# A change to a kernel

A Trainium2 kernel in raw Bass. Each change is traced through the code before it is run; then its result is given, and at the end why.

## The inputs

From the reference program:

~~~python
D_MODEL = 1024
BATCH = 1
SEQ = 256
DEPTH = 2
PLE_DIM = 256
MLA_HEADS = 8
MLA_NOPE = 64
MLA_ROPE = 32
MLA_V = 64
MLA_QK = MLA_NOPE + MLA_ROPE
MLA_Q_LORA = 384
MLA_KV_LORA = 128
ROPE_THETA = 10000.0
Q_BLOCK = 128
FNET_GROUPS = 4
GQA_Q_HEADS = 8
GQA_KV_HEADS = 2
GQA_GROUP = GQA_Q_HEADS // GQA_KV_HEADS
GQA_HEAD_DIM = 64
WINDOW = 128
WIN_BLOCK = 128
FFN_DIM = -(-8 * D_MODEL // (3 * 256)) * 256
RMS_EPS = 1e-6
IN_SPLITS = (MLA_Q_LORA, MLA_KV_LORA, MLA_ROPE,
             GQA_Q_HEADS * GQA_HEAD_DIM, GQA_KV_HEADS * GQA_HEAD_DIM, GQA_KV_HEADS * GQA_HEAD_DIM,
             D_MODEL, D_MODEL, D_MODEL)
IN_COLS = sum(IN_SPLITS)
N_HEADS = 16
HEAD_DIM = 64
ATTN_DIM = N_HEADS * HEAD_DIM
ROT_DIM = HEAD_DIM // 4
ROPE_THETA_2 = 500000.0
D_FF = 2816
FFN_RESIDUAL_WEIGHT = 0.5
N_A_LAYERS = DEPTH // 2
N_B_LAYERS = DEPTH - N_A_LAYERS
DILATION_PAIRS = ((128, 1), (512, 4), (2048, 16))
MOBA_BLOCK = 256
MOBA_TOPK = 3
MOBA_Q_CHUNK = 32
def setup_inputs(seed=0):
    out = dict(first_inputs(seed))
    for name, value in second_inputs(seed + 1).items():
        if name != "x":
            out[name + "_2"] = value
    return out
def setup_inputs(seed=0):
    import zlib
    import numpy as np
    out = dict(_drawn_inputs(seed))
    spreads = {}
    factors = {'mla_q_norm': 3.635,
     'gqa_sink': 5.743,
     'ffn1_norm_2': 8.0,
     'mix_norm_2': 8.0,
     'ffn2_norm_2': 8.0,
     'kv_norm_2': 8.0,
     'final_norm_2': 2.727}
    for name, (base, spread) in spreads.items():
        noise = np.random.default_rng([zlib.crc32(name.encode()), seed]).standard_normal(out[name].shape)
        drawn = base * np.exp(spread * noise) if base else spread * noise
        out[name] = __import__('jax').numpy.asarray(drawn.astype(out[name].dtype))
    for name, factor in factors.items():
        out[name] = (out[name] * factor).astype(out[name].dtype)
    return out
~~~

## The kernel

This version passes the check below. Parts that the changes do not touch are left out, as marked.

~~~python
import math
from collections import namedtuple
from contextlib import ExitStack
import numpy as np
import concourse.bass as bass
from concourse import mybir
P = 128
S = 256
T = S // P
D = 1024
DT = D // P
DEPTH = 2
# ... lines 13 to 15 left out
NOPE, ROPE, VD = 64, 32, 64
QK = NOPE + ROPE
# ... lines 18 to 21 left out
FGROUPS = 4
# ... lines 23 to 30 left out
NCH = FFN // CH
H2, HD2, ROT = 16, 64, 16
THETA2 = 500000.0
WINDOWS = ((128, 1), (512, 4), (2048, 16))
SLOTS = 3
UW = 2048
# ... lines 37 to 56 left out
HF_Z, HF_UQ, HF_UKV, HF_F, HF_GB, HF_BB, HF_GA, HF_BA, HF_GC, HF_BC, HF_OUT, HF_PROJ, HF_DOWN, HF_PG = (
# ... lines 58 to 86 left out
PER_LAYER = dict(
    landed=32 * UNITS1 // SLOTS, hi=UNITS1, lo=UNITS1,
    half_done=len(HALF1), turn_done=len(TURN1), score_done=2 * H1, gu_done=2 * NCH, pair_done=H1,
    half_hi=3 * FGROUPS, mirror_hi=FGROUPS, mirror_lo=FGROUPS, turn_hi=TURN_HI1.count("1"), pair_hi=H1,
    squared=14, inverse=14, gain_in=48, aux_in=32, silu=2 * T + COLUMNS,
    inner_hi=COLUMNS, inner_lo=COLUMNS, times=2 * COLUMNS, low_half=2 * COLUMNS, spread=T,
    h_ready=6, c_ready=2, x_ready=6, e_ready=2, merged=2,
# ... lines 94 to 96 left out
for _c, (_one, _) in CLASSES.items():
# ... lines 98 to 122 left out
    for units, hf in ((4, HF_GA), (2, HF_BA), (4, HF_GC), (2, HF_BC),
                      (4, HF_OUT), (1, HF_PROJ)):
# ... lines 125 to 136 left out
    def __init__(self, before=None, amid=None, rest=None, seam=False, rows_first=False):
        self.before = before or (lambda t, kt: None)
# ... lines 139 to 144 left out
class Place:
# ... lines 146 to 148 left out
    def at(self, name, n):
        key = {"landed": "landed", "gain_in": "gain_in"}.get(name.rstrip("0123456789"), name)
        per = PER_LAYER[key]
        if self.layer is None:
            v = DEPTH * per + n
        elif n >= 0:
            v = self.layer * per + n
        else:
            assert DEPTH == 2
            v = self.layer * (per + n)
        if self.chunk is not None:
            v = v + self.chunk * PER_CHUNK[key]
        return v if key in BY_DMA else v + BASE
    def read(self, cls, k):
        one, two = CLASSES[cls]
        if self.layer is None and k >= 0:
            return two[k], f"{cls}_read_{two[k]}", two[: k + 1].count(two[k])
        if k >= 0:
            return one[k], f"{cls}_read_{one[k]}", one[: k + 1].count(one[k])
        e = one[len(one) + k]
        return e, f"{cls}_read_{e}", one[: len(one) + k + 1].count(e) - one.count(e)
# ... lines 170 to 180 left out
def two_blocks(nc, A, out):
    ctx = ExitStack()
    with ctx:
# ... lines 184 to 188 left out
        raw = sb("raw", [P, SLOTS, UW])
        whi = sb("whi", [P, SLOTS, UW], F32R)
        wlo = sb("wlo", [P, SLOTS, UW], F32R)
        xs = sb("xs", [P, T, D])
        h = sb("h", [P, T * D])
        both = sb("act", [P, DT, 2, S], F32R)
        act_hi, act_lo = both[:, :, 0, :], both[:, :, 1, :]
        gains = sb("gains", [P, 2, D])
# ... lines 197 to 205 left out
        mask = sb("mask", [P, T, S])
# ... lines 207 to 249 left out
        with block2:
# ... lines 251 to 257 left out
            o2_hi = b2("o2_hi", [P, DT, S], F32R)
            o2_lo = b2("o2_lo", [P, DT, S], F32R)
        ps = ctx.enter_context(nc.psum_tensor("ps", [P, 8, 512], F32))
        hq = h[:, 0:T * H1 * QK].rearrange("p (t h c) -> p t h c", t=T, h=H1)
        ht = h[:, :].rearrange("p (t n) -> p t n", t=T)
# ... lines 263 to 272 left out
        def sem(name):
            if name not in sems:
                sems[name] = ctx.enter_context(nc.semaphore(name))
            return sems[name]
        counted = [sem(name) for name in PER_LAYER if name not in BY_DMA]
        landed = [sem(f"landed{s}") for s in range(SLOTS)]
        s_in = {n: sem(f"in_{n}") for n in ("x0", "x1", "gain", "pos", "const", "mask", "out", "out_r")}
        s_setup = sem("setup")
        s_setup_g = sem("setup_g")
        s_parts = sem("parts")
# ... lines 283 to 288 stand in the diff
        s_end_result = sem("end_result")
        blk = ctx.enter_context(nc.Block())
        def u_view(buf, u, kts, cols):
            return buf[:, u % SLOTS, 0:kts * cols].rearrange("p (k n) -> p k n", k=kts)
        def unit_words(u):
# ... lines 294 to 298 left out
            return {U_UKV: 1024, U_DFT: 2 * 3 * FCOLS}.get(u, UW)
        @blk.sync
        def _(sp):
            w = Place()
            def load(u, parts):
                sp.wait_ge(sem("lo"), w.at("lo", u - SLOTS + 1))
                assert len(parts) == 2
                for dst, src in parts:
                    sp.dma_start(dst, src).then_inc(landed[u % SLOTS], 16)
# ... lines 308 to 345 left out
            sp.dma_start(xs[:, 0, :], A["x"][0, 0:P, :]).then_inc(s_in["x0"], 16)
# ... lines 347 to 419 left out
            sp.dma_start(out[0, 0:P, :], ht[:, 0, :]).then_inc(s_in["out"], 16)
            sp.wait_ge(sem("result"), 2)
            sp.dma_start(out[0, P:S, 0:512], ht[:, 1, 0:512]).then_inc(s_in["out"], 16)
# ... lines 423 to 425 left out
        def _(pe):
            w = Place()
            def free_before(cls, k):
                _, name, n = w.read(cls, k - 2)
                pe.wait_ge(sem(name), w.at(name, n))
            def was_read(cls, k):
                _, name, n = w.read(cls, k)
                pe.wait_ge(sem(name), w.at(name, n))
            def unit_there(u):
                pe.wait_ge(sem("lo"), w.at("lo", u + 1))
            def unit_hi_there(u):
                pe.wait_ge(sem("hi"), w.at("hi", u + 1))
# ... lines 438 to 440 left out
            def product(parts, start, stop, weights_lo=None, amid=None, rows_lo=None, rows_first=False):
                def by_lo_weights(last_pass):
                    if weights_lo is not None:
                        weights_lo()
                    for i, (outs, hi, lo, whs, wls) in enumerate(parts):
                        if amid is not None:
                            amid(i)
                        for o, a in zip(outs, wls):
                            last = nc.tensor.matmul(o, hi, a, start=False,
                                                    stop=last_pass and stop and i == len(parts) - 1)
                    return last
                def by_lo_rows(last_pass):
                    if rows_lo is not None:
                        rows_lo()
                    for i, (outs, hi, lo, whs, wls) in enumerate(parts):
                        for o, a in zip(outs, whs):
                            last = nc.tensor.matmul(o, lo, a, start=False,
                                                    stop=last_pass and stop and i == len(parts) - 1)
                    return last
                for i, (outs, hi, lo, whs, wls) in enumerate(parts):
                    for o, a in zip(outs, whs):
                        nc.tensor.matmul(o, hi, a, start=start and i == 0, stop=False)
                if rows_first:
                    by_lo_rows(False)
                    return by_lo_weights(True)
                by_lo_weights(False)
                return by_lo_rows(True)
# ... lines 468 to 478 left out
            def turn(k, src, n, rows=P, bank=None):
                if bank is None:
                    free_before("turn", k)
                bank = ps[:, 2 + k % 2 if bank is None else bank, :]
                for j in range(n):
                    last = nc.tensor.transpose(bank[0:rows, j * P:(j + 1) * P], src(j), ident[:, :])
                last.then_inc(sem("turn_done"), 1)
            def stay_warm(n):
                for _ in range(n):
                    nc.tensor.transpose(ps[:, 0, 0:P], ident[:, :], ident[:, :])
# ... lines 489 to 494 stand in the diff
                        pe.wait_ge(sem(name), w.at(name, n + t + 1))
                        for g in range(2):
                            turn(k + 2 * t + g, lambda j: src[:, t, (4 * g + j) * P:(4 * g + j + 1) * P], 4)
                def before(t, kt):
                    if kt == 0:
                        turn_tile(t)
                    if kt % 4 == 0:
                        turn_hi_there(k + 2 * t + kt // 4)
                def amid(t, kt):
                    if kt == ahead:
                        turn_tile(1)
# ... lines 506 to 511 stand in the diff
                    for t in range(T):
                        for j in range(j0, min(j0 + 2, units)):
                            if j == 0:
                                free_before("half", hf + t)
                            if late and (j, t) == (units - 1, T - 1):
                                late()
                            vh, vl = u_view(whi, u + j, 2, D), u_view(wlo, u + j, 2, D)
                            outs = [ps[:, 4 + 2 * t + n, :] for n in range(2)]
                            last = unit_product(u + j, t, 2 * j,
                                                [(outs, hi[:, 2 * j + k, t * P:(t + 1) * P], lo[:, 2 * j + k, t * P:(t + 1) * P],
# ... lines 522 to 524 left out
                            if j == units - 1:
                                last.then_inc(sem("half_done"), 1)
                            elif t == T - 1:
                                last.then_inc(sem("used"), 1)
            def ffn(u, gu, tn, hf, ready, between=None, by_columns=False):
# ... lines 530 to 548 left out
                def spread_scale(t):
                    pe.wait_ge(sem("spread"), w.at("spread", nth * T + t + 1))
# ... lines 551 to 593 left out
                def inner_there(c):
                    pe.wait_ge(sem("inner_lo"), w.at("inner_lo", nth * COLUMNS + c))
# ... lines 596 to 600 left out
                def down_by_columns(u, tn):
                    hi, lo = tail[:, 0], tail[:, 1]
                    vh, vl = u_view(whi, u, 2, D), u_view(wlo, u, 2, D)
                    was_read("turn", tn + 1)
                    for n, done in ((0, s_end_left), (1, sem("half_done"))):
                        cols = slice(n * 512, (n + 1) * 512)
                        product([([ps[:, 6 + n, :]], hi[:, k, P:S], lo[:, k, P:S],
                                  [vh[:, k, cols]], [vl[:, k, cols]]) for k in range(2)],
                                False, True).then_inc(done, 1)
                def down(u, c, tiles=range(T), between=None):
                    unit_there(u)
                    start, stop = c == 0, c == NCH - 1
                    hi, lo = (tail[:, 0], tail[:, 1]) if stop else (hid_hi, hid_lo)
# ... lines 614 to 628 left out
                            last.then_inc(sem("half_done"), 1)
                    if not stop and t == T - 1:
                        last.then_inc(sem("used"), 1)
                nth = gu // (2 * NCH)
                _, diagonal, _ = scale_places(w)
# ... lines 634 to 657 left out
            def head(i, sc, tn, q, k, v, causal):
# ... lines 659 to 679 left out
                pair, odd = sc // 2, sc % 2
# ... lines 681 to 739 left out
            def layer1():
# ... lines 741 to 761 left out
                        last.then_inc(sem("half_done"), 1)
# ... lines 763 to 774 left out
                        last.then_inc(sem("half_done"), 1)
# ... lines 776 to 789 left out
                    last.then_inc(sem("half_done"), 1)
# ... lines 791 to 798 left out
                        last.then_inc(sem("half_done"), 1)
# ... lines 800 to 802 left out
                    pe.wait_ge(sem("half_hi"), w.at("half_hi", 3 * g + T))
# ... lines 804 to 817 left out
                    last.then_inc(sem("half_done"), 1)
# ... lines 819 to 834 left out
                heads = []
# ... lines 836 to 856 left out
                            last.then_inc(sem("half_done"), 1)
# ... lines 858 to 890 left out
                for t in range(T):
# ... lines 892 to 898 left out
                    last.then_inc(sem("half_done"), 1)
# ... lines 900 to 916 left out
            u, gu, tn, hf, hr = 0, 0, 0, 0, 0
# ... lines 918 to 953 left out
            def heads_here(sc):
                nonlocal tn
                heads = []
# ... lines 957 to 962 left out
            def value_block(c, j, t, hi, lo, steps=None):
                unit, half = u + 2 * c + j, hf + 2 * c + t
# ... lines 965 to 975 left out
                if j == 1:
                    last.then_inc(sem("half_done"), 1)
                elif t == T - 1:
                    last.then_inc(sem("used"), 1)
            def output_block(p, pair, tiles=range(T)):
                unit, k = u + p // 2, p % 2
                if 0 in tiles:
                    was_read("pair", pair + p)
                    if k == 0:
                        unit_there(unit)
                vh, vl = u_view(whi, unit, 2, D), u_view(wlo, unit, 2, D)
                for t in tiles:
                    if p == 0:
                        free_before("half", hf + t)
                    last = product([([ps[:, 4 + 2 * t + n, :] for n in range(2)],
                                     o2_hi[:, p, t * P:(t + 1) * P], o2_lo[:, p, t * P:(t + 1) * P],
                                     [vh[:, k, n * 512:(n + 1) * 512] for n in range(2)],
                                     [vl[:, k, n * 512:(n + 1) * 512] for n in range(2)])], p == 0, p == DT - 1)
                    if p == DT - 1:
# ... lines 995 to 1001 stand in the diff
                    for t in range(T):
                        value_block(0, j, t, hi, lo, steps)
                values, uv, uo, ho = hf, u, u + 4, hf + 2 * T
                def value_late(j, t):
                    nonlocal u, hf
                    u, hf = uv, values
                    value_block(1, j, t, hi, lo)
                    u, hf = uo, ho
# ... lines 1010 to 1026 stand in the diff
            wide_here(act_hi, act_lo, ready)
            turn_q, last_q = head_turner("q_ready", 1, q2)
            wide_here(act_hi, act_lo, beside({(0, 4 + e): lambda e=e: turn_q(e) for e in range(4)}))
            turn_k, last_k = head_turner("k_ready", 1, k2)
            heads = heads_here(0)
            def first_score():
                for k in (last_q - 1, last_q, last_k - 1, last_k):
                    was_read("turn", k)
                scores(heads[0], heads[1])
            def beside_values(turner, tile=0):
                steps = {(0, tile, 1 + e): lambda e=e: turner(e) for e in range(2)}
# ... lines 1038 to 1044 stand in the diff
            ready = ffn_here(after)
            turn_k, last_k = head_turner("k_ready", 2, k2)
# ... lines 1047 to 1053 stand in the diff
        def scale_of(w, n):
            c = stat_of(w, n)
            return stat[:, c, 1:2]
        def soft_of(i):
            return [soft[:, n, i % 4, :] for n in range(5)]
        @blk.scalar
# ... lines 1060 to 1066 stand in the diff
                        return
                    act.wait_ge(landed[u % SLOTS], w.at(f"landed{u % SLOTS}", 32 * (u // SLOTS + 1)))
                    if not at_start:
# ... lines 1070 to 1076 stand in the diff
                act.wait_ge(sem("turn_done"), w.at("turn_done", k + 1))
                bank = 2 + k % 2 if bank is None else bank
                nc.scalar.activation(dst, ps[:, bank, 0:n * P].rearrange("p (j c) -> p j c", j=n),
                                     ACT.Copy).then_inc(sem("turn_hi"), 1)
            def turned_copy(k, dst, n=4, rows=P, bank=None):
                act.wait_ge(sem("turn_done"), w.at("turn_done", k + 1))
                bank = 2 + k % 2 if bank is None else bank
                nc.scalar.activation(dst, ps[0:rows, bank, 0:n * P].rearrange("p (j c) -> p j c", j=n),
                                     ACT.Copy).then_inc(sem("turn_read_a"), 1)
            def turned_rows_hi(k, tiles=range(T), dst=act_hi):
# ... lines 1087 to 1089 left out
            def half_there(hf):
                act.wait_ge(sem("half_done"), w.at("half_done", hf + 1))
            def half_bank(hf, banks=1):
                return ps[:, 4 + 2 * (hf % 2):4 + 2 * (hf % 2) + banks, :].rearrange("p b n -> p (b n)")
            def square(n, src, scale=None):
                words = src.shape[-1]
# ... lines 1096 to 1101 left out
            def ffn(gu, tn, norm, between=None):
                nth = gu // (2 * NCH)
                scale_row, _, up_sum = scale_places(w)
# ... lines 1105 to 1108 left out
                def columns_silu(n):
                    act.wait_ge(sem("times"), w.at("times", nth * 2 * COLUMNS + n))
                    nc.scalar.activation(hid[:, :, :], hid[:, :, :], ACT.Silu).then_inc(sem("silu"), 1)
                def columns_hi(n):
                    act.wait_ge(sem("times"), w.at("times", nth * 2 * COLUMNS + n))
                    nc.scalar.activation(hid_hi[:, :, :], hid[:, :, :], ACT.Copy).then_inc(sem("inner_hi"), 1)
                def inner_there(c):
                    act.wait_ge(sem("inner_lo"), w.at("inner_lo", nth * COLUMNS + c))
# ... lines 1117 to 1155 left out
            def exps(i, scale=None, sink_h=None, causal=False):
                _, nm, sm, _, es = soft_of(i)
                if causal:
                    _, name, k = w.read("score", i)
# ... lines 1160 to 1164 left out
                for t in range(T):
                    cols = (t + 1) * P if causal else S
                    src = prob[:, i % PROBS, t, 0:cols] if scale is None else ps[:, i % 2, t * S:t * S + cols]
                    last = nc.scalar.activation(prob[:, i % PROBS, t, 0:cols], src, ACT.Exp, bias=nm[:, t:t + 1],
                                                scale=scale or (-1.0 if causal else 1.0),
                                                accum_out=sm[:, t:t + 1])
                last.then_inc(sem("expd" if scale is None else "score_read_a"), 1)
            def probs_turned(sc, tn, causal):
# ... lines 1173 to 1178 left out
                else:
                    nc.scalar.activation(probT[:, sc % 2, :, :], bank, ACT.Copy).then_inc(sem("turn_read_a"), 1)
            def pair_hi(pair, dst):
                act.wait_ge(sem("pair_done"), w.at("pair_done", pair + 1))
# ... lines 1183 to 1187 left out
            def layer1():
# ... lines 1189 to 1218 left out
                def width_hi(g):
                    for t in range(T):
                        hf = HF_F + 3 * g + t
                        half_there(hf)
                        nc.scalar.activation(fa_hi[:, t, 0:FCOLS], half_bank(hf)[:, 0:FCOLS], ACT.Identity,
                                             scale=scale_of(w, t))\
                            .then_inc(sem("half_hi"), 1)
# ... lines 1226 to 1234 left out
                        .then_inc(sem("half_hi"), 1)
# ... lines 1236 to 1239 left out
                heads = 2 * H1
# ... lines 1241 to 1263 left out
                for s in range(heads + 1):
# ... lines 1265 to 1267 left out
                    if s >= 1 and s % 2 == 0:
                        pair = (s - 1) // 2
# ... lines 1270 to 1295 left out
                def copy_proj(t):
                    half_there(HF_PROJ + t)
                    src = ps[:, 4 * t:4 * t + 2, :].rearrange("p b n -> p (b n)")
                    nc.scalar.activation(gate[:, t, :], src, ACT.Copy).then_inc(sem("half_read_a"), 1)
# ... lines 1300 to 1354 left out
            def first_split(u):
                act.wait_ge(landed[u], 32)
                for words, done_part in ((slice(0, UW // 2), s_first_hi), (slice(UW // 2, UW), sem("hi"))):
                    nc.scalar.activation(whi[:, u, words], raw[:, u, words], ACT.Copy).then_inc(done_part, 1)
                done[0] += 1
            first_split(0)
            act.dma_start(xs[:, 1, :], A["x"][0, P:S, :]).then_inc(s_in["x1"], 16)
# ... lines 1362 to 1367 left out
            with act.Fori(0, DEPTH) as li:
                w.layer = li
                done[0] = SLOTS + 1
                layer1()
                assert done[0] == UNITS1 + SLOTS + 1, done
            w.layer = None
            done[0] = SLOTS + 1
            sq, tn, hf, gu, hv = T, 0, 0, 0, 0
# ... lines 1376 to 1384 stand in the diff
                turned_rows_hi(tn, (1,), dst)
                square_tile(hv - T, 1)
                sq, tn = sq + T, tn + 4
                if again:
                    for t in range(T):
                        square_tile(hv - T, t)
                    sq += T
# ... lines 1392 to 1411 left out
            def copy_values(c, t, norm):
                half_there(hf + 2 * c + t)
                nc.scalar.activation(v2[:, t, c * 512:(c + 1) * 512], half_bank(hf + 2 * c + t), ACT.Identity,
                                     scale=scale_of(w, norm + t)).then_inc(sem("half_read_a"), 1)
# ... lines 1416 to 1423 left out
            def attend(sc, norm):
                nonlocal tn, hf
                copy_values(0, 0, norm)
                exps(sc, causal=True)
                copy_values(0, 1, norm)
                split(1)
# ... lines 1430 to 1442 stand in the diff
                hf += 2 * T
            tn += 4
            ffn_here(square_second)
            next_rows()
            copy_out(q2, sq - T)
            copy_out(k2, sq - T, early=turn_queries)
            tn += 4
# ... lines 1450 to 1456 stand in the diff
            copy_out(k2, shared, between=lambda: turned_rows_hi(tn, (0,)))
            split(1)
            turned_rows_hi(tn, (1,))
            tn += 4
            ffn_here()
            next_rows()
            tn += 4
            copy_out(q2, sq - T)
# ... lines 1465 to 1471 stand in the diff
            for c in range(2):
                cols = slice(c * 512, (c + 1) * 512)
                act.wait_ge(s_end_added, c + 1)
# ... lines 1475 to 1477 left out
                nc.scalar.activation(junk[:, cols], xs[:, 1, cols], ACT.Square, scale=float(D) ** -0.5,
# ... lines 1479 to 1481 left out
            nc.scalar.activation(ht[:, 1, 512:D], ht[:, 1, 512:D], ACT.Copy, scale=scale_of(w, n))\
                .then_inc(s_end_result, 1)
            act.wait_ge(s_end_result, 1)
            act.dma_start(out[0, P:S, 512:D], ht[:, 1, 512:D]).then_inc(s_in["out_r"], 16)
        @blk.vector
        def _(dve):
            w = Place()
            done = [0]
            links = [0]
            def link(ins):
                ins.then_inc(sem("v_link"), 1)
                links[0] += 1
                dve.wait_ge(sem("v_link"), w.at("v_link", links[0]))
            def split(n):
                for _ in range(n):
                    u = done[0]
                    if w.layer is None and u == len(ENDS2):
                        return
                    dve.wait_ge(sem("hi"), w.at("hi", u + 1))
                    words = unit_words(u) if w.layer is not None else UW
                    nc.vector.tensor_tensor(wlo[:, u % SLOTS, 0:words], raw[:, u % SLOTS, 0:words],
                                            whi[:, u % SLOTS, 0:words].bitcast(F32), ALU.subtract)\
                        .then_inc(sem("lo"), 1)
                    done[0] += 1
# ... lines 1506 to 1524 left out
            def half_there(hf):
                dve.wait_ge(sem("half_done"), w.at("half_done", hf + 1))
            def half_bank(hf, banks=1):
                return ps[:, 4 + 2 * (hf % 2):4 + 2 * (hf % 2) + banks, :].rearrange("p b n -> p (b n)")
            def scaled(n, g, dst, src, cols=None):
                dve.wait_ge(sem("inverse"), w.at("inverse", n + 1))
                dve.wait_ge(sem(f"gain_in{g % 2}"), w.at(f"gain_in{g % 2}", 16 * ((g + 1) // 2)))
# ... lines 1532 to 1534 left out
            def gained(g, dst, src):
                dve.wait_ge(sem(f"gain_in{g % 2}"), w.at(f"gain_in{g % 2}", 16 * ((g + 1) // 2)))
# ... lines 1537 to 1539 left out
            def ffn(gu, tn, norm, share, first=None, then=None):
                nth = gu // (2 * NCH)
# ... lines 1542 to 1546 left out
                def silu_there(n):
                    dve.wait_ge(sem("silu"), w.at("silu", nth * (2 * T + COLUMNS) + n))
# ... lines 1549 to 1552 left out
                def add_low(n, dst, g):
                    dve.wait_ge(sem("low_half"), w.at("low_half", nth * 2 * COLUMNS + n))
# ... lines 1555 to 1557 left out
                def gate_columns():
                    add_low(1, hid, 0)
                    rows = scale_row.unsqueeze(1).to_broadcast([P, CH // P, S])
                    nc.vector.tensor_tensor(hid[:, :, :], hid[:, :, :], rows, ALU.mult).then_inc(sem("times"), 1)
# ... lines 1562 to 1566 left out
                def columns_lo():
                    dve.wait_ge(sem("inner_hi"), w.at("inner_hi", nth * COLUMNS + 1))
# ... lines 1569 to 1580 left out
                _, name, k = w.read("turn", tn + 2 * T - 1)
# ... lines 1582 to 1606 left out
            def shifts(i, add=None, scale=1.0, sink_h=None, causal=False):
                mx, nm, _, _, _ = soft_of(i)
                dve.wait_ge(sem("score_done"), w.at("score_done", i + 1))
                if add is None:
                    link(nc.vector.tensor_reduce(mx, ps[:, i % 2, :].rearrange("p (t n) -> p t n", t=T),
                                                 AX.X, ALU.max))
                    nc.vector.tensor_scalar(nm, mx, -scale, None, ALU.mult).then_inc(sem("shift"), 1)
                    return
                if i >= PROBS:
                    dve.wait_ge(sem("turn_done"), w.at("turn_done", turn_of(i - PROBS) + 1))
                nc.vector.memset(nm if sink_h is not None else mx, 0.0)
                if sink_h is None:
                    for t in range(T):
                        cols = (t + 1) * P if causal else S
                        last = nc.vector.tensor_tensor_reduce(
                            out=prob[:, i % PROBS, t, 0:cols], in0=ps[:, i % 2, t * S:t * S + cols],
                            in1=add[:, t, 0:cols], scale=-scale, scalar=3e38, op0=ALU.add, op1=ALU.min,
                            accum_out=nm[:, t:t + 1])
                    last.then_inc(sem("score_read_v"), 1)
                    return
                for t in range(T):
                    cols = (t + 1) * P if causal else S
                    last = nc.vector.tensor_tensor_reduce(
                        out=prob[:, i % PROBS, t, 0:cols], in0=ps[:, i % 2, t * S:t * S + cols],
                        in1=add[:, t, 0:cols], scale=scale, scalar=-3e38, op0=ALU.add, op1=ALU.max,
                        accum_out=mx[:, t:t + 1])
                last.then_inc(sem("score_read_v"), 1)
                _, name, n = w.read("score", i)
                dve.wait_ge(sem(name), w.at(name, n))
                nc.vector.tensor_scalar(nm, mx, sink[:, sink_h:sink_h + 1], -1.0, ALU.max, ALU.mult)\
                    .then_inc(sem("shift"), 1)
            def normalise(i, ready, with_sink=False, causal=False):
                _, _, sm, rs, es = soft_of(i)
# ... lines 1640 to 1652 left out
            def residual(n, g, hf, t):
                scaled(n, g, ht[:, t, :], half_bank(hf, 2)).then_inc(sem("half_read_v"), 1)
                _, name, k = w.read("half", hf)
# ... lines 1656 to 1663 left out
            def add_inverse(n, hf, t):
                _, name, k = w.read("half", hf)
# ... lines 1666 to 1671 left out
                gained(g, ht[:, t, :], xs[:, t, :]).then_inc(sem("h_ready"), 1)
            def layer1():
                nonlocal half_hi
                half_hi = 0
# ... lines 1676 to 1684 left out
                def rotate_keys():
                    r = ROPE // 2
                    shape = [P, T, 1, r]
                    _, name, k = w.read("half", HF_Z + 5)
# ... lines 1689 to 1731 left out
                        dve.wait_ge(sem("half_hi"), w.at("half_hi", half_hi))
# ... lines 1733 to 1739 left out
                    dve.wait_ge(sem("half_hi"), w.at("half_hi", half_hi))
# ... lines 1741 to 1751 left out
                heads = 2 * H1
# ... lines 1753 to 1780 left out
                def times_gate(dst, t, n0, n1, gate_hf, src):
                    _, name, k = w.read("half", gate_hf)
# ... lines 1783 to 1787 left out
                for s in range(heads + 1):
                    head_shifts(s + 1)
                    if s >= 1 and s % 2 == 0:
                        pair = (s - 1) // 2
                        k = pair % (H1 // 2)
                        hi, lo = (co_hi, co_lo) if pair < H1 // 2 else (oc_hi, oc_lo)
# ... lines 1794 to 1799 left out
                def add_branch(t, gate_hf, hf, ready):
                    half_there(hf)
                    times_gate(gate, t, 0, D, gate_hf, half_bank(hf, 2))
                    _, name, k = w.read("half", hf)
# ... lines 1804 to 1841 left out
                def embed(t):
                    _, name, k = w.read("half", HF_PG + t)
# ... lines 1844 to 1851 left out
                def next_row(n, t):
                    dve.wait_ge(sem("v_link"), w.at("v_link", links[0]))
                    inverse_there(n)
                    nc.vector.scalar_tensor_tensor(ht[:, t, :], eg[:, t, :], stat[:, stat_of(w, n), 1:2], xg[:, t, :],
                                                   ALU.mult, ALU.add).then_inc(sem("h_ready"), 1)
# ... lines 1857 to 1884 left out
            half_hi = 0
# ... lines 1886 to 1888 left out
            nc.vector.tensor_tensor(ht[:, 0, :], xs[:, 0, :], gains[:, 0, :], ALU.mult).then_inc(sem("h_ready"), 1)
            turned_rows_lo(TN_MIX, 0)
            for u in range(2):
                for words, there, n in ((slice(0, UW // 2), s_first_hi, u + 1),
                                        (slice(UW // 2, UW), sem("hi"), w.at("hi", u + 1))):
# ... lines 1894 to 1896 left out
                last.then_inc(sem("lo"), 1)
                done[0] += 1
            dve.wait_ge(s_in["x1"], 16)
            nc.vector.tensor_tensor(ht[:, 1, :], xs[:, 1, :], gains[:, 0, :], ALU.mult).then_inc(sem("h_ready"), 1)
            n_parts = [0]
            def parts(ins):
                ins.then_inc(s_parts, 1)
# ... lines 1904 to 1938 left out
            def norm_tile(t, added=None):
                if added is not None:
                    _, name, k = w.read("half", added)
                    dve.wait_ge(sem(name), w.at(name, k))
                gained(n // 2, ht[:, t, :], xs[:, t, :]).then_inc(sem("h_ready"), 1)
            def add_tile(t, scale):
                half_there(hf + t)
                if scale is None:
                    nc.vector.tensor_tensor(xs[:, t, :], xs[:, t, :], half_bank(hf + t, 2), ALU.add)\
                        .then_inc(sem("half_read_v"), 1)
# ... lines 1949 to 1962 stand in the diff
                turned_rows_lo(tn, 0, lo, hi, (1,))
                split(1)
                turned_rows_lo(tn, 1, lo, hi)
                n, tn, hf = n + T, tn + 4, hf + T
            def ffn_here():
                nonlocal tn, gu
                def first_norm():
                    if n // 2 < 7:
                        norm_tile(0, hf)
                ffn(gu, tn, n - T, 0.5, lambda: add_tile(0, 0.5), first_norm)
# ... lines 1973 to 1980 left out
            def attend(sc, mask_n):
                nonlocal tn
                dve.wait_ge(s_in["mask"], 16 * mask_n)
# ... lines 1984 to 1992 stand in the diff
                        pair_lo(sc // 2 + pair, o2_lo[:, pair, :], o2_hi[:, pair, :])
                    if s <= H2 and s % 2:
# ... lines 1995 to 2000 stand in the diff
            add_and_norm(0.5)
            split(8)
            hf += 4 * T
# ... lines 2004 to 2008 left out
            add_and_norm(0.5, o2_lo, o2_hi)
            for t in range(T):
                norm_tile(t)
# ... lines 2012 to 2027 left out
            scaled(n, n // 2, ht[:, 0, :], xs[:, 0, :]).then_inc(sem("result"), 1)
            g = n // 2
            for c, there in ((0, s_end_left), (1, None)):
# ... lines 2031 to 2035 left out
                nc.vector.scalar_tensor_tensor(xs[:, 1, cols], ps[:, 6 + c, :], fold[:, 1:2], xs[:, 1, cols],
                                               ALU.mult, ALU.add).then_inc(s_end_added, 1)
# ... lines 2038 to 2045 left out
        def _(pool):
            w = Place()
            links = [0]
            def link(ins):
                ins.then_inc(sem("g_link"), 1)
# ... lines 2051 to 2058 left out
            def load_gain(row, slot, after=None):
                if after is not None:
                    pool.wait_ge(sem(after[0]), w.at(*after))
                pool.dma_start(gains[:, slot, :], A["gains"][bass.ds(row, 1), :].partition_broadcast(P)
                               .rearrange("p a n -> p (a n)")).then_inc(sem(f"gain_in{slot}"), 16)
            def rotate(src, dst, c, s, n_heads, half, ready):
                tiles = src[0].shape[1]
                words = tiles * n_heads * half
# ... lines 2067 to 2082 left out
            def layer1(li):
# ... lines 2084 to 2099 left out
                halves = (hq[:, :, :, NOPE:NOPE + r], hq[:, :, :, NOPE + r:QK])
# ... lines 2101 to 2145 left out
            words = T * (ROPE // 2)
# ... lines 2147 to 2192 left out
            def rotate_heads(buf, ready, after, n_ready):
                v = buf[:, :, :].rearrange("p t (h c) -> p t h c", h=H2)
                for t in range(T):
                    one = slice(t, t + 1)
                    pool.wait_ge(sem("half_read_a"), w.at("half_read_a", after - T + t + 1))
                    halves = (v[:, one, :, 0:ROT // 2], v[:, one, :, ROT // 2:ROT])
# ... lines 2199 to 2234 left out
    half = ROPE // 2
    freq1 = (np.float32(THETA1) ** (-np.arange(half, dtype=np.float32) / np.float32(half)))
    freq1 = freq1.astype(np.float32).reshape(1, half)
    half = ROT // 2
# ... lines 2239 to 2285 left out
~~~

## The check

Each version is built for the chip and then run in the instruction-level simulator with its race detector on. The run must end, and the outputs must be finite and agree with the reference within bounds. A version can fail by a data race, a semaphore race, a deadlock, NaN or inf, wrong values, a read of memory that it has not written, or a refusal by the build. The simulator fills memory that was never written with NaN and refuses most reads of bytes that still belong to an earlier tile.

## Change 1, to the kernel above

~~~diff
--- before.py
+++ after.py
@@ -283,6 +283,10 @@
         s_ident = sem("ident_ready")
         s_first_hi = sem("first_hi")
         s_end_left = sem("end_left")
+        s_half_out = sem("half_out")
+        s_half_added = sem("half_added")
+        s_half_row = sem("half_row")
+        s_half_hi = sem("half_hi")
         s_end_added = sem("end_added")
         s_end_squared = sem("end_squared")
         s_end_gained = sem("end_gained")
@@ -489,6 +493,9 @@
             def rows(k, name, n, src=None, ahead=AHEAD_TWO, first_turned=False, rows_first=False):
                 src = ht if src is None else src
                 turned = [first_turned, False]
+                def turn_half(g):
+                    turned[0] = True
+                    turn(k + g, lambda j: src[:, 0, (4 * g + j) * P:(4 * g + j + 1) * P], 4)
                 def turn_tile(t):
                     if not turned[t]:
                         turned[t] = True
@@ -506,6 +513,7 @@
                 def rest(t, kt):
                     if kt % 4 == 0:
                         was_read("turn", k + 2 * t + kt // 4)
+                turn_tile.half = turn_half
                 return Ready(before, amid, rest, True, rows_first), turn_tile
             def wide_job(u, units, hf, hi, lo, ready=None, late=None):
                 for j0 in range(0, units, 2):
@@ -995,7 +1003,14 @@
                         last.then_inc(sem("half_done"), 1)
                     elif (k, t) == (1, T - 1):
                         last.then_inc(sem("used"), 1)
-            def mix(heads, pair, hi, lo, steps):
+            def last_block(p, pair, t, n):
+                unit, k = u + p // 2, p % 2
+                if (t, n) == (0, 0):
+                    was_read("pair", pair + p)
+                wh, wl = (buf[:, k, n * 512:(n + 1) * 512] for buf in (u_view(whi, unit, 2, D), u_view(wlo, unit, 2, D)))
+                return product([([ps[:, 4 + 2 * t + n, :]], o2_hi[:, p, t * P:(t + 1) * P],
+                                 o2_lo[:, p, t * P:(t + 1) * P], [wh], [wl])], False, True)
+            def mix(heads, pair, hi, lo, steps, nth):
                 nonlocal u, hf
                 ready, turn_rows = h_rows(AHEAD_ONE)
                 for j in range(2):
@@ -1010,17 +1025,20 @@
                 others = {2 * j + t: lambda j=j, t=t: value_late(j, t) for j in range(2) for t in range(T)}
                 last = H2 // 2 - 1
                 others.update({2 * p + 4 + t: lambda p=p, t=t: output_block(p, pair, (t,))
-                               for p in range(last - 1) for t in range(T) if t == 0 or p < last - 3})
+                               for p in range(last - 1) for t in range(T)})
                 attend(heads, values, others)
                 heads[-1].turn()
                 output_block(last - 1, pair, (0,))
                 outputs(heads[-2], heads[-1])
-                output_block(last - 3, pair, (1,))
-                output_block(last, pair, (0,))
-                output_block(last - 2, pair, (1,))
                 output_block(last - 1, pair, (1,))
-                turn_rows(0)
-                output_block(last, pair, (1,))
+                last_block(last, pair, 0, 0).then_inc(s_half_out, 1)
+                last_block(last, pair, 0, 1).then_inc(sem("half_done"), 1)
+                last_block(last, pair, 1, 0)
+                pe.wait_ge(s_half_row, nth)
+                turn_rows.half(0)
+                last_block(last, pair, 1, 1).then_inc(sem("half_done"), 1)
+                pe.wait_ge(sem("h_ready"), w.at("h_ready", hr - 1))
+                turn_rows.half(1)
                 u, hf = uo + 4, ho + T
                 return ready
             ready = ffn_here(h_rows(AHEAD_ONE)[0])
@@ -1038,7 +1056,7 @@
                 steps.update({(1, 0, 2 + e): lambda e=e: turner(2 + e) for e in range(2)})
                 steps[1, 1, 3] = first_score
                 return steps
-            ready = mix(heads, 0, act_hi, act_lo, beside_values(turn_k, 1))
+            ready = mix(heads, 0, act_hi, act_lo, beside_values(turn_k, 1), 1)
             ready = ffn_here(ready)
             after, turn_after = h_rows(AHEAD_ONE)
             wide_here(o2_hi, o2_lo, ready, lambda: turn_after(0))
@@ -1047,7 +1065,7 @@
             wide_here(act_hi, act_lo, beside({(1, 4 + e): lambda e=e: turn_k(e) for e in range(4)}, ready))
             turn_q, last_q = head_turner("q_ready", 2, q2)
             heads = heads_here(H2)
-            ready = mix(heads, H2 // 2, o2_hi, o2_lo, beside_values(turn_q))
+            ready = mix(heads, H2 // 2, o2_hi, o2_lo, beside_values(turn_q), 2)
             ffn_here(ready)
         def stat_of(w, n):
             return n % PER_LAYER["squared"] if w.layer is not None else n
@@ -1060,7 +1078,7 @@
         def _(act):
             w = Place()
             done = [0]
-            def split(n):
+            def split(n, halves=False):
                 for _ in range(n):
                     u = done[0]
                     if w.layer is None and u == len(ENDS2):
@@ -1070,7 +1088,11 @@
                         name, k = w.end_of(u - SLOTS)
                         act.wait_ge(sem(name), w.at(name, k))
                     words = unit_words(u) if w.layer is not None else UW
-                    nc.scalar.activation(whi[:, u % SLOTS, 0:words], raw[:, u % SLOTS, 0:words], ACT.Copy)\
+                    half = words // 2 if halves else 0
+                    if halves:
+                        nc.scalar.activation(whi[:, u % SLOTS, 0:half], raw[:, u % SLOTS, 0:half], ACT.Copy)\
+                            .then_inc(s_half_hi, 1)
+                    nc.scalar.activation(whi[:, u % SLOTS, half:words], raw[:, u % SLOTS, half:words], ACT.Copy)\
                         .then_inc(sem("hi"), 1)
                     done[0] += 1
             def turned_hi(k, dst, n=4, bank=None):
@@ -1376,9 +1398,10 @@
             def square_tile(ready, t):
                 act.wait_ge(sem("half_read_v"), w.at("half_read_v", ready + t + 1))
                 square(sq + t, xs[:, t, :])
-            def next_rows(again=False, dst=act_hi):
+            def next_rows(again=False, dst=act_hi, was_split=False):
                 nonlocal sq, tn
-                split(1)
+                if not was_split:
+                    split(1)
                 turned_rows_hi(tn, (0,), dst)
                 square_tile(hv - T, 0)
                 split(1)
@@ -1430,13 +1453,17 @@
                 for s in range(1, H2 + 2):
                     if s < H2:
                         exps(sc + s, causal=True)
+                    if s == 5:
+                        split(1)
                     if s >= 2 and s % 2:
                         pair = (s - 2) // 2
                         pair_hi((sc // 2) + pair, o2_hi[:, pair, :])
                     if 1 <= s <= H2:
                         probs_turned(sc + s - 1, tn + s - 1, True)
-                    if s in (2, 4, 8, 12):
+                    if s in (2, 8, 12):
                         split(1)
+                    if s == H2:
+                        split(1, halves=True)
                     if s in (3, 4):
                         copy_values(1, s - 3, norm)
                 tn += H2
@@ -1450,7 +1477,7 @@
             split(1)
             attend(0, sq - T)
             hf, hv = hf + T, hv + T
-            next_rows()
+            next_rows(was_split=True)
             ffn_here()
             next_rows(again=True, dst=o2_hi)
             shared = sq - 2 * T
@@ -1465,7 +1492,7 @@
             turn_queries(between=1)
             attend(H2, shared)
             hf, hv = hf + T, hv + T
-            next_rows()
+            next_rows(was_split=True)
             ffn_here()
             square_tile(hv - T, 0)
             n = sq + 1
@@ -1949,14 +1976,43 @@
                 else:
                     nc.vector.scalar_tensor_tensor(xs[:, t, :], half_bank(hf + t, 2), fold[:, t:t + 1], xs[:, t, :],
                                                    ALU.mult, ALU.add).then_inc(sem("half_read_v"), 1)
+            def first_tile_by_halves(nth):
+                for c in range(2):
+                    cols = slice(c * 512, (c + 1) * 512)
+                    if c == 0:
+                        dve.wait_ge(s_half_out, nth)
+                        added, name, k = s_half_added, None, nth
+                    else:
+                        half_there(hf)
+                        _, name, k = w.read("half", hf)
+                        added = sem(name)
+                    nc.vector.tensor_tensor(xs[:, 0, cols], xs[:, 0, cols], ps[:, 4 + 2 * (hf % 2) + c, :], ALU.add)\
+                        .then_inc(added, 1)
+                    dve.wait_ge(added, k if name is None else w.at(name, k))
+                    g = n // 2
+                    dve.wait_ge(sem(f"gain_in{g % 2}"), w.at(f"gain_in{g % 2}", 16 * ((g + 1) // 2)))
+                    nc.vector.tensor_tensor(ht[:, 0, cols], xs[:, 0, cols], gains[:, g % 2, cols], ALU.mult)\
+                        .then_inc(s_half_row if c == 0 else sem("h_ready"), 1)
+            def split_half(c):
+                u = done[0]
+                if c == 0:
+                    dve.wait_ge(s_half_hi, n_halves[0] + 1)
+                else:
+                    dve.wait_ge(sem("hi"), w.at("hi", u + 1))
+                cols = slice(c * UW // 2, (c + 1) * UW // 2)
+                ins = nc.vector.tensor_tensor(wlo[:, u % SLOTS, cols], raw[:, u % SLOTS, cols],
+                                              whi[:, u % SLOTS, cols].bitcast(F32), ALU.subtract)
+                if c == 1:
+                    ins.then_inc(sem("lo"), 1)
+                    done[0] += 1
+                    n_halves[0] += 1
+            n_halves = [0]
             def add_and_norm(scale=None, lo=act_lo, hi=act_hi):
                 nonlocal n, tn, hf
                 if scale is None:
-                    add_tile(0, scale)
-                    norm_tile(0, hf)
+                    first_tile_by_halves(n_halves[0])
                 else:
-                    split(1)
-                split(1)
+                    split(2)
                 turned_rows_lo(tn, 0, lo, hi, (0,))
                 add_tile(1, scale)
                 norm_tile(1, hf + 1)
@@ -1984,9 +2040,11 @@
                 for i in range(H2):
                     head_turns[sc + i] = tn + i
                 for s in range(H2 + 3):
+                    if s == H2 - 2:
+                        shifts(sc + s, add=mask, scale=float(HD2) ** -0.5, causal=True)
                     if 1 <= s <= H2 and s % 2 == 0:
                         normalise(sc + s - 1, ("expd", sc + s), causal=True)
-                    if s < H2:
+                    if s < H2 and s != H2 - 2:
                         shifts(sc + s, add=mask, scale=float(HD2) ** -0.5, causal=True)
                     if s >= 4 and s % 2 == 0:
                         pair = (s - 3) // 2
@@ -1995,6 +2053,8 @@
                         normalise(sc + s - 1, ("expd", sc + s), causal=True)
                     if s in (1, 5, 7, 11, 16):
                         split(1)
+                    if s > H2:
+                        split_half(s - H2 - 1)
                 tn += H2
             tn += 4
             ffn_here()
~~~

### Trace

1. Hunks in order.
- New semaphores `s_half_out`, `s_half_added`, `s_half_row`, `s_half_hi`.
- `rows`: `turn_half(g)`, attached as `turn_tile.half` (turn banks 2/3, `ht` tile 0).
- `last_block`: one 512-column piece of the last output pair, banks 4..7.
- `mix`: new argument `nth`; second-tile output blocks for p = 4, 5 move into `others` (keys 13, 15); new tail.
- Calls pass nth 1 and 2.
- ScalarE `split(halves)`: `whi` in two pieces. `next_rows(was_split)`. `attend` splits move from s=4 to s=5, with a halved one at s=16.
- VectorE: `first_tile_by_halves` (xs, ht, bank 4 then 5), `split_half`, `add_and_norm` loses one split, `shifts` for s=14 goes first, `split_half` at s=17, 18.

2. Unit counts. ScalarE before: 1 after `copy_values(0, 1, norm)`, s in (2,4,8,12), then one opening `next_rows`: 6. After: 1, s = 2, 5, 8, 12, and 16 halved: 6, with `was_split=True` dropping the seventh. VectorE before: s in (1,5,7,11,16) is 5, plus the first of `add_and_norm`: 6. After: 5 plus the two `split_half` calls, which raise `lo` and `done[0]` once: 6. For `scale=0.5`, two before the rows and `split(2)` now. The counts agree.

3. Could the earlier halved split starve? It waits `w.end_of(u - SLOTS)`. Mix uses units v0..v3, then o0..o3; then FFN g0, g1. The exact index at attend start is not printed. Split times and release points give a reading: o3 released by o0 (p=1, t=1, key 7) before s=8, g0 by o1 (p=3, t=1, key 11) before s=12, g1 by o2 (p=5, t=1, now key 15) before s=16. That fits the moved block exactly, and a start one unit earlier only needs an older release. Only if f-3 were o3 would it wait on pair 7, whose `pair_hi` is after it at s=17; the split times do not suggest that, though the deciding lines are left out.

4. Does every output block still run? Old t=1 blocks: p=0..3 in `others`, then 4, 7(t0), 5, 6, 7. New: p=0..5 both tiles at keys 4..15, then 6(t0), 6(t1), then four pieces of 7. Key 15 needs a step 15 in `attend`, whose body is left out; there are H2 = 16 heads and 14 was already a key. The `used` increments for o0..o2 come from p=1, 3, 5 at t=1. `half_done` rises by 1 at (0,1) and (1,1): two, as before.

5. Accumulation. `last_block` passes `start=False, stop=True`, so no `first_mm` clears a bank. Transposes between (1,0) and (1,1) go to bank 2 + k%2; the Trainium skill's PSUM page says a clear covers only the bank holding the output. Banks 6 and 7 keep their sums.

6. Does VectorE read bank 4 while TensorE writes it? `last_block(last, pair, 0, 0).then_inc(s_half_out, 1)` is the last write to bank 4; VectorE waits `s_half_out` >= nth. TensorE is then in bank 5, 6 or 7, and the same page counts collisions per bank and quadrant. For c=1, `half_there(hf)` waits `half_done` from (0,1). The index `4 + 2 * (hf % 2) + c` matches `4 + 2 * t + n` for t=0, as `half_bank(hf + t, 2)` did. Bank 4 is reused only after `half_read_v`, raised by c=1, which issues after the wait on `s_half_added`.

7. Values of nth. `n_halves[0]` is 0 before the first attend; `split_half(0)` waits 1, and `split_half(1)` makes it 1. `first_tile_by_halves(1)` waits `s_half_out` 1, `s_half_added` 1 and raises `s_half_row` to 1; TensorE waits nth=1. The second trip uses 2 throughout. These raw counters lie outside the `Fori`, so no BASE offset is needed.

8. Row halves. c=0 writes ht columns 0..511 after waiting for its own xs add; `turn_half(0)` reads (0..3)*128, the same 512, after `s_half_row`. c=1 raises `h_ready`; `turn_half(1)` reads 512..1023 after `h_ready` at `hr - 1`. Tile 0's old wait was `n + 1`; with `h_rows` advancing hr by T=2, which is in left-out lines but fits, that equals hr - 1. `turned[0] = True` keeps `before(0, 0)` from turning again. Slots k and k+1 are those of the old `turn_tile(0)`, each with its own `free_before`.

9. A cycle at the tail? TensorE waits `s_half_row` before (1,1). VectorE's preceding work is s=17 `split_half(0)`, s=18 `pair_lo` for pair (18-3)//2 = 7, then `split_half(1)`. `split_half(0)` needs ScalarE s=16, which follows `probs_turned` of head 15; that needs normalise 15, done at VectorE s=16. Pair 6's lo is also at s=16. Pair 7's hi at ScalarE s=17 needs TensorE's `outputs`, which needs none of the later waits. The chain is acyclic under step 3's reading.

10. The split halves. ScalarE writes whi words 0..1023, raises `s_half_hi`, then writes 1024..2047 and raises `hi`. VectorE reads 0..1023 after `s_half_hi`, the rest after `hi`. Overwriting `wlo` is safe because ScalarE waited for the slot's release before either half. `lo` rises only with the second half; in-order VectorE finishes the first before it. The raw reload waits on `lo`, so neither half is overwritten early.

11. `shifts(14)` before `normalise(13)`. Soft slots are 14%4=2 and 13%4=1: disjoint. The prob slot waits on head 14-PROBS; with PROBS at least 2 that head was normalised by s=13. Does scores 14 come before turn 13 in TensorE's order? Odd steps already run shifts(s) before normalise(s-1), and `scores(heads[0], heads[1])` shows scores issued in pairs; the loop body is left out, so some hang risk remains.

12. Weighing. No printed line gives a race, an unwritten read or a wrong value. The riskiest new access is VectorE reading bank 4 mid-tail, closed by `dve.wait_ge(s_half_out, nth)`. What remains is a possible wait cycle, from the earlier slot release or the s=14 swap, both resting on unseen loop lines and neither indicated. The forecast is a pass, with a deadlock as the alternative.

Verdict before the run: it passes the check (chance of passing: 82 in 100).

### Result

The version failed with a data race.

~~~text
RaceCondition: Single-core race (core 0)
READ(raw) without proper synchronization with prior op WRITE(raw) that updates landed2 to 2064, but this READ only waited on landed2 >= 2048. The prior op is SDMA packets on HWDGE queue of SP (qSPDynamicHW) engines 0,1,2,3,4,5,6,7,8,9,10,11,12,13,14,15 (#389 on engine 0).
Prior Instruction I-777 :  SP DMACopy wait:S[lo]>=193 out=[dt.float32@raw_set+4096:[[6144, 128], [512, 4], [1, 256]]] in=[dt.float32@ffn2_w_gate_2_dram_set+1441792:[[2816, 128], [360448, 4], [1, 256]]] queue=qSPDynamicHW mode=Copy oob_is_err=True cce_op=AluOpType.bypass single_packet=False ant_dge_precooked=True  update:S[landed2]+=16
Current Instruction I-11358 : DVE TensorTensor wait:S[half_hi]>=1 out=[dt.float32r@wlo_set+4096:[[6144, 128], [1, 1024]]] in=[dt.float32@raw_set+4096:[[6144, 128], [1, 1024]], dt.float32@whi_set+4096:[[6144, 128], [1, 1024]]] op=AluOpType.subtract 
~~~

## Trying a fix

VectorE reads the first half of `raw` slot 2 behind `half_hi>=1` alone, while the DMA raising `landed2` to 2064 may still be writing; only 2048 is known. `s_half_hi = sem("half_hi")` set this off: `PER_LAYER` already has `half_hi`, and `sem(name)` returns an existing semaphore. Layer 1 increments that one in `width_hi`, and its waits go through `w.at` with `BASE`. So `split_half(0)`, waiting for raw 1 after the layers, passes at once, before ScalarE's `landed` wait and halved copy. Step 7 treated it as a fresh counter. The repair can give the halves their own semaphore, starting at zero; renaming at the declaration serves both users. The names `half_out`, `half_added` and `half_row` collide with no printed name.

~~~diff
--- before.py
+++ after.py
@@ -287,5 +287,5 @@
         s_half_added = sem("half_added")
         s_half_row = sem("half_row")
-        s_half_hi = sem("half_hi")
+        s_half_hi = sem("split_half_hi")
         s_end_added = sem("end_added")
         s_end_squared = sem("end_squared")
~~~

With its own counter, `split_half(0)` waits for ScalarE's first half-copy, which follows the `landed` wait for both DMAs of the unit; the second trip waits for 2. One more semaphore is allocated. The wait now really blocks, so a cycle that the early pass hid could appear: the halved split at s=16 needs its slot released, likely by the block at key 15, whose loop is left out. The printed order suggests no cycle. Chance of passing: 83 in 100.

The patched version passed the check.

The pass confirms that the wait on `s_half_hi` met the layer counter and that a separate name cures it. No split or block of the change is given up; the only added order is the wait the change intended. The feared cycle did not appear in the simulator, though the left-out loop behind key 15 stays unread; the patched version was not run on a chip. No other printed name needs mending.

## Why change 1 failed

The rule comes from the code's own cache: `sem` creates a semaphore only `if name not in sems`, and `counted` has already called it on the names in `PER_LAYER` that are not in `BY_DMA`. A second request for a name shares its count.

Before the change, VectorE read `raw` and `whi` for these units only behind `sem("hi")`, which ScalarE raises after its `landed` wait. A chip would be exposed too: the Trainium skill's DMA page says that data has landed only at the full completion count, so this read may take stale words (not run).

The trace in hindsight. Step 1 listed all four names under "New semaphores", which is false of `s_half_hi`, and step 7 built its "raw counters" on that. Its last sentence is false of `s_half_hi`, which `width_hi` also raises inside the `Fori`. The trace never looked the names up among the existing ones, although `PER_LAYER`, `sem` and `pe.wait_ge(sem("half_hi"), w.at("half_hi", 3 * g + T))` are all printed.

Step 10's "VectorE reads 0..1023 after `s_half_hi`" is therefore false. Its claim that overwriting `wlo` is safe falls for the first half as well, since it leaned on ScalarE having waited first. Step 9's "`split_half(0)` needs ScalarE s=16" was false of the failing version too. So was step 12's "No printed line gives a race", and the riskiest new access was this read of `raw` and `whi`, not the read of bank 4.

The hang feared in steps 3 and 11 did not appear: the one-line patch leaves those lines alone, and the patched version ran to its end in the simulator.

To carry over. When a change adds semaphores through a name-caching helper, look each name up among those already registered; a reused counter also counts the increments of its first use, so a wait for a raw count may pass before the new increments come.
